# A change to a kernel

A Trainium2 kernel in raw Bass. Each change is traced through the code before it is run; then its result is given, and at the end why.

## The inputs

From the reference program:

~~~python
D_MODEL = 1024
BATCH = 1
SEQ = 2048
DEPTH = 1
DEC_BATCH = 1
DEC_SEQ = 32
PAST_LEN = 2048
CHUNK = 64
POOL_WINDOWS = (2, 4, 8, 16)
N_POOL_GROUPS = 4
POOL_GROUP_DIM = 128
POOL_WIDTH = N_POOL_GROUPS * POOL_GROUP_DIM
POOL_OUT_GROUP = D_MODEL // N_POOL_GROUPS
POOL_BUF = max(POOL_WINDOWS) - 1
N_HEADS = 8
N_KV_HEADS = 2
HEAD_DIM = 64
Q_GROUP = N_HEADS // N_KV_HEADS
ATTN_WIDTH = N_HEADS * HEAD_DIM
KV_WIDTH = N_KV_HEADS * HEAD_DIM
WINDOW = 128
WINDOW_CHUNKS = WINDOW // CHUNK
ROPE_DIM = HEAD_DIM // 4
ROPE_THETA = 500000.0
D_FF = 4 * D_MODEL
RMS_EPS = 1e-6
IN_WIDTH = POOL_WIDTH + ATTN_WIDTH + 2 * KV_WIDTH + 2 * D_MODEL
kernel_name = "hybrid_pool_swa_sink_streaming_step"
_drawn_inputs = setup_inputs
def setup_inputs(seed: int = 0) -> dict:
    key = jax.random.key(seed)
    ks = jax.random.split(key, 20)
    f32 = jnp.float32
    kv_buf = min(WINDOW, PAST_LEN)
    n = lambda k, s, sc: jax.random.normal(k, s, f32) * sc
    return {
        "x_prompt": n(ks[0], (BATCH, SEQ, D_MODEL), 1.0),
        "x_sample": n(ks[1], (DEC_BATCH, DEC_SEQ, D_MODEL), 1.0),
        "cache_k": n(ks[2], (DEPTH, DEC_BATCH, kv_buf, N_KV_HEADS, HEAD_DIM), 1.0),
        "cache_v": n(ks[3], (DEPTH, DEC_BATCH, kv_buf, N_KV_HEADS, HEAD_DIM), 1.0),
        "state_pool": n(ks[4], (DEPTH, DEC_BATCH, POOL_BUF, POOL_WIDTH), 1.0),
        "norm_mix": 1.0 + n(ks[5], (DEPTH, D_MODEL), 0.02),
        "w_in": n(ks[6], (DEPTH, D_MODEL, IN_WIDTH), D_MODEL ** -0.5),
        "sinks": n(ks[7], (DEPTH, N_HEADS), 0.5),
        "w_pool": n(ks[8], (DEPTH, N_POOL_GROUPS, POOL_GROUP_DIM, POOL_OUT_GROUP), POOL_GROUP_DIM ** -0.5),
        "pool_scale": 1.0 + n(ks[9], (DEPTH, D_MODEL), 0.02),
        "w_attn_up": n(ks[10], (DEPTH, ATTN_WIDTH, D_MODEL), ATTN_WIDTH ** -0.5),
        "w_out": n(ks[11], (DEPTH, D_MODEL, D_MODEL), D_MODEL ** -0.5),
        "norm_mlp": 1.0 + n(ks[12], (DEPTH, D_MODEL), 0.02),
        "w_up": n(ks[13], (DEPTH, D_MODEL, D_FF), D_MODEL ** -0.5),
        "w_down": n(ks[14], (DEPTH, D_FF, D_MODEL), D_FF ** -0.5),
        "norm_final": 1.0 + n(ks[15], (D_MODEL,), 0.02),
    }
def setup_inputs(seed=0):
    import zlib
    import numpy as np
    out = dict(_drawn_inputs(seed))
    spreads = {}
    factors = {'sinks': 8.0, 'pool_scale': 6.159, 'norm_mlp': 3.367, 'norm_final': 2.844}
    for name, (base, spread) in spreads.items():
        noise = np.random.default_rng([zlib.crc32(name.encode()), seed]).standard_normal(out[name].shape)
        drawn = base * np.exp(spread * noise) if base else spread * noise
        out[name] = __import__('jax').numpy.asarray(drawn.astype(out[name].dtype))
    for name, factor in factors.items():
        out[name] = (out[name] * factor).astype(out[name].dtype)
    return out
~~~

## The kernel

This version passes the check below. Parts that the changes do not touch are left out, as marked.

~~~python
from contextlib import ExitStack
import numpy as np
import concourse.bass as bass
from concourse import mybir
F32 = mybir.dt.float32
F32R = mybir.dt.float32r
ALU = mybir.AluOpType
ACT = mybir.ActivationFunctionType
AX = mybir.AxisListType.X
P = 128
D = 1024
KD = D // P
SEQ, DEC = 2048, 32
TB = 512
NB = SEQ // TB
CH = 64
# ... lines 17 to 20 left out
KV = 2
G = 4
PBUF = 15
PAST = 2048
CACHE = 128
DFF = 4096
NQ = DFF // D
WIDTH = P * KD
CMAX = TB + DEC
# ... lines 30 to 35 left out
ORD = [0, 4, 1, 5, 2, 6, 3, 7]
# ... lines 37 to 42 left out
PLAN = [MIXER] + [mixer_plan(ORD)] * (NB - 1)
M_MLP = len(MIXER)
M_OUT = M_MLP - KD
UNITS = M_MLP + 2 * KD * NQ
AO_WIDTH = (NJ + 1) * P
RAW = 4
# ... lines 49 to 55 left out
HT = TB // 2
QW = 4 * P
PAIRS = 4
PHASES = 2 * NQ
# ... lines 60 to 63 left out
RING = 8
QUAD = {1: 0, 5: 1, 3: 2, 7: 3, 6: 4, 2: 5, 4: 6}
SUM = {5: 0, 6: 1, 7: 2, 3: 3}
SPLIT_PHASES = (0, 2, 4, 6, 7)
# ... lines 68 to 72 left out
def build(nc, x0, x123, weights, consts, vectors, tables, state_s, kcache_t, vcache, kold, vold,
          y0, y123, k_new, v_new, p_new, k_old_out, v_old_out, ks_new, vs_new, ps_new):
    with ExitStack() as ctx:
# ... lines 76 to 81 left out
        def cols(b):
            return CMAX if b == 0 else TB
# ... lines 84 to 86 left out
        def region(size):
            at = top[0]
            top[0] = at + (size + 31) // 32 * 32
            return at
        def place(name, shape, at, dt=F32):
            return nc.alloc_sbuf_tensor_at(name, shape, dt, offset=at)
        def own(name, shape, dt=F32):
            return place(name, shape, region(4 * int(np.prod(shape[1:]))), dt)
        n7_bytes = 7 * PAIRS * HT * 4
        n_bytes = KD * CMAX * 4
        hT = own("hT", [P, KD, CMAX])
        xT = own("xT", [P, KD, CMAX])
        at_n, at_m = region(2 * n7_bytes), region(2 * n7_bytes)
        at_w, at_r, at_z = region(RING * 2 * QW * 4), region(RAW * WIDTH * 4), region(2 * 8 * HT * 4)
        rms, acc = own("rms", [P, CMAX]), own("acc", [P, CMAX])
# ... lines 102 to 111 left out
        nH, nL = place("nH", [P, KD, CMAX], at_n, F32R), place("nL", [P, KD, CMAX], at_n + n_bytes, F32R)
        n_tail = at_n + 2 * n_bytes
        rope = place("rope", [P, 2, CMAX], n_tail)
        qbuf = place("qbuf", [P, NJ * CMAX], n_tail + 8 * CMAX)
        pr = place("pr", [P, 2, 4 * P], n_tail + 24 * CMAX)
        prT = place("prT", [P, 2, 4 * P], n_tail + 24 * CMAX + 4096)
        n7H, n7L = (place(f"n7{x}", [P, 7, PAIRS, HT], at_n + i * n7_bytes, F32R) for i, x in enumerate("HL"))
        midH, midL = place("midH", [P, KD, CMAX], at_m, F32R), place("midL", [P, KD, CMAX], at_m + n_bytes, F32R)
        m_tail = at_m + 2 * n_bytes
        attH, attL = (place(f"att{x}", [P, NJ, CMAX], m_tail + i * 16 * CMAX, F32R) for i, x in enumerate("HL"))
        vA = place("vA", [P, NT, P], m_tail + 32 * CMAX)
        vS = place("vS", [KEYS_S, P], m_tail + 32 * CMAX + 2048)
        kcT = place("kcT", [P, CH], m_tail + 32 * CMAX + 2560)
        m7H, m7L = (place(f"m7{x}", [P, 7, PAIRS, HT], at_m + i * n7_bytes, F32R) for i, x in enumerate("HL"))
        half_bytes = RING * QW * 4
        wring = place("wring", [P, RING, 2, QW], at_w, F32R)
        wm = [place(f"wm{h}", [P, 2, 2, WIDTH], at_w + h * half_bytes, F32R) for h in range(2)]
        xbs = [place(f"xb{h}", [P, 3, XWMAX], at_w + h * half_bytes) for h in range(2)]
        diffs = [place(f"diff{h}", [P, XWMAX], at_w + h * half_bytes + 12 * XWMAX) for h in range(2)]
        raw = place("raw", [P, RAW, WIDTH], at_r)
        rawq = place("rawq", [P, 2 * RAW, QW], at_r)
        work = place("work", [P, 3, CMAX], at_z)
        sq = place("sq", [P, 2, XWMAX], at_z + 12 * CMAX)
        zt = place("zt", [P, 2, 8, HT], at_z)
        wsum = [place("wsum0", [P, 4, QW], m_tail), place("wsum1", [P, 4, QW], n_tail + 8 * CMAX)]
        wsplit = [place("wsplit0", [P, 3, 2, QW], m_tail + 4 * QW * 4, F32R),
                  place("wsplit1", [P, 3, 2, QW], at_w + half_bytes, F32R)]
        n_split = len(SPLIT_PHASES) * PAIRS
        sums_d = nc.dram_tensor("weight_sums", [PHASES * PAIRS, P, 4, QW], F32, kind="Internal").ap()
# ... lines 141 to 154 left out
        def pview(t, b):
            return t[:, 0:2, 0:CMAX // 2] if b == 0 else t[:, 0:1, 0:TB]
# ... lines 157 to 187 left out
        blocks = range(NB)
        later = range(1, NB)
        norms = [("x", 0)]
        for b in blocks:
            norms += [("h", b)] + ([("x", b + 1)] if b + 1 < NB else []) + [("f", b)]
# ... lines 193 to 196 left out
        s_sq = Signal("squared", [(*n, k) for n in norms for k in range(KD)])
        s_acc = Signal("squares_added", [(*n, k) for n in norms for k in range(1, KD)])
# ... lines 199 to 240 left out
        pairs = [(p,) for p in range(PHASES * PAIRS)]
        split_pairs = [(p,) for (p,) in pairs if p // PAIRS in SPLIT_PHASES]
# ... lines 243 to 245 left out
        out_pairs = [(b, j) for b in later for j in range(PAIRS)]
# ... lines 247 to 249 left out
        ups = [(b, q, j) for b in later for q in range(NQ) for j in range(PAIRS)]
# ... lines 251 to 255 left out
        s_H5, s_L5, s_H2, s_L2 = (Signal(f"hid7_{n}", ups) for n in ("high5", "low5", "high2", "low2"))
        s_add = Signal("down_product_added", [(b, q, j, r) for b in later for q in range(NQ) for j, r in ORDER if r != 2])
        def wait(eng, signal, *item):
            eng.wait_ge(signal.sem, signal.count[item])
        splits = []
        for b in blocks:
            splits += [("mix", b, i) for i in range(M_MLP)]
            if b == 0:
                splits += [("plain", 0, n) for n in range(2 * KD * NQ)]
# ... lines 265 to 268 left out
        at, landed, holder = 0, [0] * (2 * RAW), {}
        for item in splits:
            width = 1 if item[0] == "tok" else 2
            slot = at % (2 * RAW)
# ... lines 273 to 277 left out
            at += width
# ... lines 279 to 285 left out
        for p in range(PHASES * PAIRS):
            landed[p % 2] += 32 if p // PAIRS in SPLIT_PHASES else 16
            set_count[p] = landed[p % 2]
        def is_split(b, t):
            return presplit(t // NT7, ORDER[t % NT7][1])
        def raw_tokens(b, lo, hi):
            return [t for t in range(lo, hi) if t < TOKENS and not is_split(b, t)]
        def ring_slot(b, t):
            return (t + SHIFT[b]) % RING
        def wait_split_low(eng, *item):
            eng.wait_ge(w_low, split_no[item])
        def wait_raw(eng, *item):
            eng.wait_ge(raw_in[raw_at[item]], raw_count[item])
        def unit_width(i):
            return AO_WIDTH if MIXER[i][0] == "ao" else WIDTH
        def unit_row(b, i):
            return MIXER.index(PLAN[b][i])
        def mlp_row(q, down, tile):
            return M_MLP + 2 * KD * q + KD * down + tile
        def plain_row(n):
            return mlp_row(n // 16, n // 8 % 2, ORD[n % 8])
        def base(b):
            return 0 if b == 0 else UNITS + (b - 1) * (M_MLP + TOKENS)
        def wait_product(eng, b, i):
            eng.wait_ge(prod_done, base(b) + i + 1)
        def wait_plain(eng, n):
            eng.wait_ge(prod_done, M_MLP + n + 1)
        def wait_token(eng, b, t):
            eng.wait_ge(prod_done, base(b) + M_MLP + t + 1)
        def hid(q, i):
# ... lines 316 to 328 stand in the diff
        def _(sp):
            def raw_place_free(*item):
                for before in raw_free[item]:
                    wait_split_low(sp, *before)
                    if before[0] == "plain":
                        wait(sp, s_S, before[2] // 2)
            def load_mixer_unit(b, i):
                raw_place_free("mix", b, i)
                w, slot = unit_width(i), raw_at["mix", b, i]
                sp.dma_start(raw[:, slot // 2, 0:w], weights[unit_row(b, i), :, 0:w]).then_inc(raw_in[slot], 16)
            def load_plain_unit(n):
                raw_place_free("plain", 0, n)
                slot = raw_at["plain", 0, n]
                sp.dma_start(raw[:, slot // 2, :], weights[plain_row(n), :, :]).then_inc(raw_in[slot], 16)
            def load_raw_token(b, t):
                raw_place_free("tok", b, t)
                slot = raw_at["tok", b, t]
                ph, (j, r) = t // NT7, ORDER[t % NT7]
                if r in (1, 2, 4):
                    tile, lo = (j + PAIRS, QW) if r == 4 else (j, (r - 1) * QW)
                    src = weights[mlp_row(ph // 2, ph % 2, tile), :, lo:lo + QW]
                else:
                    src = sums_d[ph * PAIRS + j, :, SUM[r], :]
                sp.dma_start(rawq[:, slot, :], src).then_inc(raw_in[slot], 16)
            def load_split_token(b, t):
                ph, (j, r) = t // NT7, ORDER[t % NT7]
                if t >= RING:
                    wait_token(sp, b, t - RING)
# ... lines 357 to 360 left out
                at = SPLIT_PHASES.index(ph) * PAIRS + j
                slot = ring_slot(b, t)
                sp.dma_start(f(wring[:, slot, :, :]), split_d[at, :, SUM[r], :, :]).then_inc(ring_in[slot], 16)
            def load_rope(b):
# ... lines 365 to 367 left out
                if b == 0:
                    sp.dma_start(rope[:, :, TB:CMAX], tables[:, :, SEQ:SEQ + DEC]).then_inc(rope_in, 16)
# ... lines 370 to 387 left out
            for n in range(2 * KD * NQ):
# ... lines 389 to 392 left out
            for b in later:
                for i in range(RAW if b > 1 else 0, M_MLP):
                    load_mixer_unit(b, i)
                if b == 1:
                    for s in range(2):
                        sp.wait_ge(set_out[s], set_count[PHASES * PAIRS - 2 + s])
                ahead = 0
                for t in range(-RING, TOKENS):
# ... lines 401 to 405 left out
                    if b + 1 < NB and 0 <= t < NT7 and t % 3 == 2 and t // 3 < KD:
# ... lines 407 to 410 left out
                    if b + 1 < NB and t == TOKENS - NT7 + 4:
                        wait_token(sp, b, TOKENS - NT7 - 1)
                        load_rope(b + 1)
                    if b + 1 < NB and t in (TOKENS - 16, TOKENS - 12, TOKENS - 8, TOKENS - 4):
# ... lines 415 to 417 left out
        def _(pe):
            def stream(out, b, lhs, rhs, first, last):
                for s, lo, hi in ((0, 0, 272), (1, 272, CMAX)) if b == 0 else ((0, 0, TB),):
# ... lines 421 to 434 left out
            def wait_read(b, i):
                if i < 2:
                    if b == 1:
                        pe.wait_ge(down_added, hid(NQ - 1, KD - 2 + i))
                    if b > 1:
                        wait(pe, s_add, b - 1, NQ - 1, 2 + i, 3)
# ... lines 441 to 470 left out
            def sum_squares(kind, b):
                wait(pe, s_acc, kind, b, KD - 1)
                if (kind, b) == ("x", 0):
                    pe.wait_ge(start, 1)
                if kind == "f" and b + 1 < NB:
# ... lines 476 to 478 left out
                stream(auxA, 0 if (kind, b) in (("x", 0), ("h", 0), ("f", 0)) else 1, ones[:, :], acc, True, True).then_inc(s_sum.sem, 1)
            def transpose_v(b):
# ... lines 481 to 488 left out
                if b == 0:
                    ins = nc.tensor.transpose(auxA[0:DEC, 0, 0:P], work[:, 1, TB:CMAX], ident)
                ins.then_inc(s_vt.sem, 1)
            def scores(b, c):
# ... lines 493 to 499 left out
                for g in range(KV):
# ... lines 501 to 508 left out
                    for pair in range(2):
                        at = pair * P
# ... lines 511 to 513 left out
                        ins = nc.tensor.matmul(bank[:, at:at + P], q, keys[:, :, t * CH:(t + 1) * CH],
# ... lines 515 to 568 left out
            def plain_down(q):
                for i in range(KD):
# ... lines 571 to 581 left out
                    if (q, i) == (NQ - 1, 0):
                        sum_squares("x", 1)
            def token(b, ph, k, kps):
# ... lines 585 to 614 left out
                for kp in kps:
                    if ph == 0 and k in (0, 4):
                        wait(pe, s_gL2 if k == 0 else s_gL5, b, kp)
                    if down and k in (0, 4):
                        wait(pe, s_L5 if k == 0 else s_L2, b, q, kp)
# ... lines 620 to 623 left out
                    ins = nc.tensor.matmul(out, wl, xh, start=False, stop=kp == PAIRS - 1, skip_group_check=True)
                if kps[-1] == PAIRS - 1:
                    ins.then_inc(prod_done, 1)
            def phase(b, ph):
# ... lines 628 to 641 left out
                else:
                    for k in range(6):
                        token(b, ph, k, every)
                    if ph == 2 and b + 1 < NB:
                        sum_squares("x", b + 1)
                for k in range(6, NT7):
                    token(b, ph, k, every)
            for b in blocks:
                for i in range(M_MLP):
                    mixer_product(b, i)
                    between(b, i)
                if b == 0:
                    for q in range(NQ):
                        plain_up(q)
                        plain_down(q)
                else:
                    for ph in range(PHASES):
                        phase(b, ph)
            sum_squares("f", NB - 1)
        @block.scalar
        def _(act):
            def copy(out, in_, scale=1.0):
                return nc.scalar.activation(out, in_, ACT.Copy, scale=scale)
            def split_high(b, i):
                wait_raw(act, "mix", b, i)
                w = unit_width(i)
                copy(wm[HALF[b]][:, i % 2, 0, 0:w], raw[:, raw_at["mix", b, i] // 2, 0:w]).then_inc(w_high, 1)
            def split_high_plain(n):
                wait_raw(act, "plain", 0, n)
                copy(wm[0][:, n % 2, 0, :], raw[:, raw_at["plain", 0, n] // 2, :]).then_inc(w_high, 1)
            def split_high_token(b, t):
                wait_raw(act, "tok", b, t)
# ... lines 674 to 684 stand in the diff
                    wait(act, s_acc, *norms[at - 1], KD - 1)
                nc.scalar.activation(sview(squares(kind, b, k), b if kind != "x" or b == 0 else 1),
                                     sview(src[:, tile_at(kind, b, k), :], b if kind != "x" or b == 0 else 1),
                                     ACT.Square).then_inc(s_sq.sem, 1)
            def root(kind, b):
                wait(act, s_sum, kind, b)
                nc.scalar.activation(sview(inverse(kind), b), pview(auxA, b), ACT.Sqrt, bias=eps,
                                     scale=1.0 / D).then_inc(s_root.sem, 1)
            def gained_high(kind, b, k):
                src, gain = (xT, g_mix) if kind == "x" else (hT, g_mlp)
                copy(nH[:, k, 0:cols(b)], src[:, k, 0:cols(b)], gain[:, k:k + 1]).then_inc(s_nH.sem, 1)
            def exps(b, c):
                wait(act, s_negm, b, c)
                n, w = (KV, KEYS_S) if c == NC else (4, P)
                for i in range(n):
                    at = i % (n // KV) * w
                    nc.scalar.activation(pr[:, c % 2, i * w:(i + 1) * w], auxA[:, i * KV // n, at:at + w], ACT.Exp,
                                         bias=negm[:, i:i + 1], scale=SCALE, accum_out=rsum[:, i:i + 1])
                nc.scalar.activation(esink[:, 0:n], sinkd[:, 0:n], ACT.Exp).then_inc(s_exp.sem, 1)
            def copy_probs(b, c):
                wait(act, s_pt, b, c)
                if c == NC:
                    copy(prT[0:KEYS_S, 0, 0:2 * P], auxB[0:KEYS_S, 1, 0:2 * P]).then_inc(s_ptS.sem, 1)
                else:
                    copy(prT[:, c % 2, :], auxB[:, 1, :]).then_inc(s_ptS.sem, 1)
            def attn_high(b, c):
                wait(act, s_pv, b, c)
                w = DEC if c == NC else CH
# ... lines 713 to 717 left out
            def pooled_high(b, g):
# ... lines 719 to 721 left out
                if b == 0:
                    ins = copy(midH[:, POOLED + g, TB:CMAX], diff[:, XWMAX - DEC:XWMAX])
# ... lines 724 to 729 left out
            def gain_pair(b, m):
                j = m % PAIRS
                if m == 0:
                    wait(act, s_pL, b, G - 1)
                if m < PAIRS and j >= 2:
                    wait(act, s_gL5, b, j - 2)
                to = z(j, 0, 2) if m < PAIRS else z(j, 3, 7, 3)
                copy(to, halves(hT[:, m, 0:TB]), g_mlp[:, m:m + 1]).then_inc(s_g.sem, 1)
            def gain_pair_high(b, m):
                j = m % PAIRS
                if m < PAIRS:
# ... lines 741 to 745 left out
            def step(b, i):
# ... lines 747 to 789 left out
                if i == 6:
# ... lines 791 to 793 left out
                    if b == 1:
                        act.wait_ge(set_out[0], set_count[PHASES * PAIRS - 2])
                    copy(vA[:, :, :], auxA[:, 1, :].rearrange("p (t f) -> p t f", t=NT)).then_inc(s_vA.sem, 1)
                    if b in (0, NB - 1):
# ... lines 798 to 802 left out
                    if b == NB - 1:
# ... lines 804 to 813 left out
                if i == 20 and b in (0, NB - 1):
# ... lines 815 to 819 left out
            def sums_high(p):
                st, split = p % 2, p // PAIRS in SPLIT_PHASES
# ... lines 822 to 827 left out
            def sums_out(p):
                ph = p // PAIRS
                if ph in SPLIT_PHASES:
                    wait(act, s_SL, p)
                    at = SPLIT_PHASES.index(ph) * PAIRS + p % PAIRS
                    act.dma_start(split_d[at], f(wsplit[p % 2][:, :, :, :])).then_inc(set_out[p % 2], 16)
            def sums_step(n):
                if n % 2:
                    sums_out(n // 2)
                    if n // 2 + 1 < PHASES * PAIRS:
                        sums_high(n // 2 + 1)
            def plain_split_ahead(n):
                if n < 2 * KD * NQ:
                    split_high_plain(n)
                else:
                    split_high(1, n - 2 * KD * NQ)
# ... lines 844 to 847 left out
                    plain_split_ahead(n + 2)
                    act.wait_ge(relu_done, hid(q, i))
                    y = work[:, i % 2, :]
                    nc.scalar.activation(midH[:, m, :], y, ACT.Square).then_inc(hid_high, 1)
                    nc.scalar.activation(y, y, ACT.Square).then_inc(hid_sq, 1)
                    if q == 0 and i >= 4:
                        if i == 4:
                            act.wait_ge(x_in, 16)
                        square("x", 1, 2 * i - 8, xT)
                        square("x", 1, 2 * i - 7, xT)
                    sums_step(n)
            def plain_down(q):
                for i in range(KD):
                    n = 16 * q + KD + i
                    wait_plain(act, n)
                    plain_split_ahead(n + 2)
                    if q == NQ - 1:
                        m = ORD[i]
                        gained_high("x", 1, i)
                        if i == 0:
                            root("x", 1)
                        act.wait_ge(down_added, hid(q, i))
                        square("f", 0, i, hT)
                        wait(act, s_sq, "f", 0, i)
                        copy(hT[:, m, :], hT[:, m, :], g_fin[:, m:m + 1]).then_inc(s_fg.sem, 1)
                    sums_step(n)
            def copy_p1(b, q, j):
                if j >= 2:
# ... lines 876 to 881 stand in the diff
            def copy_p5(b, q, j):
                copy(z(j, 3, 4), bank_c(j).unsqueeze(1)).then_inc(s_z2.sem, 1)
            def copy_u2(b, q, j):
                copy(z(j, 0, 1), bank_a(j).unsqueeze(1)).then_inc(s_z0.sem, 1)
            def square_z01(b, q, j):
                wait(act, s_y01, b, q, j)
                nc.scalar.activation(z(j, 0, 2), z(j, 0, 2), ACT.Square).then_inc(s_q01.sem, 1)
            def square_z2(b, q, j):
                wait(act, s_y2, b, q, j)
                nc.scalar.activation(z(j, 3, 4), z(j, 3, 4), ACT.Square).then_inc(s_q2.sem, 1)
            def square_z3(b, q, j):
                wait(act, s_y3, b, q, j)
                nc.scalar.activation(z(j, 6, 7), z(j, 6, 7), ACT.Square).then_inc(s_q3.sem, 1)
            def high5(b, q, j):
                wait(act, s_T2, b, q, j)
                if (b, q, j) == (NB - 1, 0, 0):
                    act.wait_ge(kv_out, 64)
                copy(m7H[:, 0:5, j, :], z(j, 1, 6)).then_inc(s_H5.sem, 1)
            def high2(b, q, j):
                wait(act, s_T4, b, q, j)
                copy(m7H[:, 5:7, j, :], z(j, 6, 8)).then_inc(s_H2.sem, 1)
            def weights_ahead(b, t):
                for n in raw_tokens(b, t + RING, t + RING + 1):
                    split_high_token(b, n)
            def up_step(b, q, k):
                if k == 0:
                    copy_p1(b, q, 0)
                if k == 1:
# ... lines 910 to 933 left out
                if k == 11:
                    square_z2(b, q, 0)
                    square_z01(b, q, 1)
                if k == 12:
                    square_z2(b, q, 1)
                if k == 13:
                    high5(b, q, 0)
                if k == 14:
                    square_z3(b, q, 0)
                    high5(b, q, 1)
                if k == 16:
                    high2(b, q, 0)
                    square_z3(b, q, 1)
                if k == 17:
                    high2(b, q, 1)
                if k == 23:
                    square_z01(b, q, 2)
                if k == 25:
                    square_z2(b, q, 2)
                    square_z01(b, q, 3)
                if k == 26:
                    square_z2(b, q, 3)
                    high5(b, q, 2)
                if k == 27:
                    square_z3(b, q, 2)
                    high5(b, q, 3)
                    high2(b, q, 2)
                    square_z3(b, q, 3)
# ... lines 962 to 967 stand in the diff
                    wait(act, s_sq, "f", b, n)
                    copy(hT[:, m, 0:TB], hT[:, m, 0:TB], g_fin[:, m:m + 1]).then_inc(s_fg.sem, 1)
            def down_step(b, q, k):
                weights_ahead(b, (2 * q + 1) * NT7 + k)
# ... lines 972 to 977 stand in the diff
                if b + 1 < NB:
                    if k == 0:
                        wait(act, s_y3, b, q, 3)
                        root("x", b + 1)
                    if k % 2 and k < 2 * KD:
                        gained_high("x", b + 1, k // 2)
                    if k in (24, 25):
                        split_high(b + 1, k - 24)
                for n, at in enumerate((8, 10, 14, 16, 22, 24, 27, 27)):
                    if k == at:
                        final_square(b, n)
            split_high(0, 0)
            act.wait_ge(vec_in, 16)
            for k in range(KD):
                act.wait_ge(x_first[k], 16)
                gained_high("x", 0, k)
            split_high(0, 1)
            for k in range(KD):
                square("x", 0, k, xT)
            act.wait_ge(start, 1)
            for b in blocks:
                for i in range(M_MLP):
                    step(b, i)
                if b == 0:
                    root("h", 0)
                    sums_high(0)
                    for q in range(NQ):
# ... lines 1005 to 1007 left out
                for q in range(NQ):
# ... lines 1009 to 1014 left out
            root("f", NB - 1)
            for part in range(KD // 2):
                store_y(NB - 1, part)
            for part in range(KD // 2):
                act.wait_ge(y_out[part], 16 * NB)
# ... lines 1020 to 1022 left out
        def _(dve):
# ... lines 1024 to 1042 left out
            def add_square(kind, b, k):
                wait(dve, s_sq, kind, b, k)
                n = cols(b)
                if k == 1:
                    tt(acc[:, 0:n], squares(kind, b, 0)[:, 0:n], squares(kind, b, 1)[:, 0:n], ALU.add).then_inc(s_acc.sem, 1)
                elif k > 1:
                    wait(dve, s_acc, kind, b, k - 1)
                    tt(acc[:, 0:n], acc[:, 0:n], squares(kind, b, k)[:, 0:n], ALU.add).then_inc(s_acc.sem, 1)
# ... lines 1051 to 1066 left out
            def final(b, k):
                stt(out=hT[:, k, 0:cols(b)], in0=hT[:, k, 0:cols(b)], scalar=g_fin[:, k:k + 1],
                    in1=acc[:, 0:cols(b)], op0=ALU.mult, op1=ALU.mult).then_inc(s_y.sem, 1)
            def rotate(b, i):
                n = cols(b)
                q, partner = work[:, i % 2, :], work[:, 2, :]
                if i == 0:
                    wait(dve, s_tab, b)
                    if b == 1:
                        dve.wait_ge(set_out[1], set_count[PHASES * PAIRS - 1])
# ... lines 1077 to 1080 left out
                if i == NJ:
                    by_chunk = lambda ap: ap[:, 0:TB].rearrange("p (t s n) -> p t s n", s=2, n=CH)
                    ins = tt(k_chunks, by_chunk(q), by_chunk(partner), ALU.add)
                    if b == 0:
                        ins = tt(kT[:, 2 * K_HALF:], q[:, TB:CMAX], partner[:, TB:CMAX], ALU.add)
                else:
                    by_chunk = lambda ap: ap[:, 0:TB].rearrange("p (c n) -> p c n", c=NC)
                    ins = tt(qC[:, :, i, :], by_chunk(q), by_chunk(partner), ALU.add)
                    if b == 0:
                        ins = tt(qS[:, i, :], q[:, TB:CMAX], partner[:, TB:CMAX], ALU.add)
                ins.then_inc(s_q.sem, 1)
                wait(dve, s_q, b, i)
            def row_max(b, c):
# ... lines 1094 to 1097 left out
                if b == 0 and c == 0:
                    link(nc.vector.tensor_scalar(sc[:, :, :, CH:P], sc[:, :, :, CH:P], MASKED, None, ALU.add))
# ... lines 1100 to 1102 left out
            def norm_probs(b, c):
                wait(dve, s_exp, b, c)
                n, w = (KV, KEYS_S) if c == NC else (4, P)
                link(tt(den[:, 0:n], rsum[:, 0:n], esink[:, 0:n], ALU.add))
# ... lines 1107 to 1109 left out
            def attn_low(b, c):
                wait(dve, s_aH, b, c)
                w = DEC if c == NC else CH
                at = slice(c * CH, c * CH + w)
                low(attL[:, :, at], auxB[:, 0, 0:NJ * w].rearrange("p (j n) -> p j n", j=NJ),
                    attH[:, :, at]).then_inc(s_aL.sem, 1)
            def xp_out(b, m):
# ... lines 1117 to 1120 left out
                src, to = pview(prod[m % 2], b), xbs[1 - HALF[b]][:, m % 3, :]
                if b == 0:
                    tt(to[:, 16:16 + 272], src[:, 0, :], rms[:, 0:272], ALU.mult)
                    tt(to[:, 16 + 272:XW], src[:, 1, 0:240], rms[:, 272:TB], ALU.mult)
                    ins = tt(to[:, XWMAX - DEC:XWMAX], src[:, 1, 240:272], rms[:, TB:CMAX], ALU.mult)
                else:
                    ins = tt(to[:, 16:XW], src[:, 0, :], rms[:, 0:TB], ALU.mult)
                ins.then_inc(s_xb.sem, 1)
            def scale_gate(b, kind, m, to):
                tt(sview(to, b), pview(prod[m % 2 if kind == "gp" else 0], b), sview(rms, b),
                   ALU.mult).then_inc(s_gz.sem, 1)
            def gate_pool(b, m):
                wait(dve, s_pp, b, m)
                wait(dve, s_gp, b, m)
                h = sview(hT[:, m, :], b)
                stt(out=h, in0=h, scalar=1.0, in1=pview(auxB, b), op0=ALU.add, op1=ALU.mult).then_inc(s_pool.sem, 1)
            def merge(b, i, m):
                n = cols(b)
                wait(dve, s_ga, b, m)
                t = work[:, m % 2, :]
                stt(out=sview(t, b), in0=sview(t, b), scalar=1.0, in1=pview(prod[i % 2], b),
                    op0=ALU.add, op1=ALU.mult).then_inc(s_gat.sem, 1)
                wait(dve, s_gat, b, m)
                wait(dve, s_pool, b, m)
                stt(out=hT[:, m, 0:n], in0=hT[:, m, 0:n], scalar=p_scale[:, m:m + 1], in1=t[:, 0:n],
                    op0=ALU.mult, op1=ALU.add).then_inc(s_mrg.sem, 1)
            def gain_pair(b, m):
                j, pos = m % PAIRS, ORD.index(m)
# ... lines 1149 to 1155 stand in the diff
                tt(z(j, 4, 5), z(j, 3, 4), z(j, 0, 1), ALU.subtract).then_inc(s_gT3.sem, 1)
                wait(dve, s_gT3, b, j)
                stt(out=z(j, 5, 6), in0=z(j, 4, 5), scalar=-1.0, in1=z(j, 1, 2), op0=ALU.mult,
# ... lines 1159 to 1165 stand in the diff
                kind, m = PLAN[b][i]
                n = cols(b)
                if kind == "ao":
                    gate_pool(b, m)
                wait_product(dve, b, i)
                if i == NJ + 1:
                    v = work[:, m % 2, :]
                    tt(sview(v, b), pview(prod[i % 2], b), sview(rms, b), ALU.mult).then_inc(s_vn.sem, 1)
                if kind == "xp":
                    xp_out(b, m)
                if kind == "gp":
                    if b > 0:
                        dve.wait_ge(y_out[m // 2], 16 * b)
                    scale_gate(b, kind, m, hT[:, m, :])
                if kind == "ga":
                    scale_gate(b, kind, m, work[:, m % 2, :])
                if kind == "ao":
                    merge(b, i, m)
                if kind == "out":
                    tt(sview(hT[:, m, :], b), sview(xT[:, m, :], b), pview(prod[i % 2], b), ALU.add).then_inc(s_h.sem, 1)
                if b > 0 and i == 0:
                    link(nc.vector.tensor_copy(k_before, k_halves[:, 1, TB // 2 - CH:TB // 2]))
                if i == 6:
                    wait(dve, s_vA, b)
                    if b > 0:
                        link(nc.vector.tensor_copy(vB[CH:P, 0, :], vB[CH:P, NT, :]))
                    nc.vector.tensor_copy(vB[0:CH, 0:NT, :], vA[0:CH, :, :])
                    nc.vector.tensor_copy(vB[CH:P, 1:NT + 1, :], vA[CH:P, :, :]).then_inc(s_vB.sem, 1)
# ... lines 1194 to 1204 left out
                if kind == "out" and b == 0:
                    gained_low("h", b, m)
                    add_square("h", b, m)
# ... lines 1208 to 1224 left out
            def sums_low(n):
                p = n // 2
                if n % 2 == 0 and p // PAIRS in SPLIT_PHASES:
                    wait(dve, s_SH, p)
                    low(wsplit[p % 2][:, :, 1, :], wsum[p % 2][:, 0:3, :], wsplit[p % 2][:, :, 0, :]).then_inc(s_SL.sem, 1)
            def plain_split_ahead(n):
                if n < 2 * KD * NQ:
                    split_low_plain(n)
                else:
                    split_low(1, n - 2 * KD * NQ)
            def plain_up(q):
                for i in range(KD):
# ... lines 1237 to 1248 left out
                    if q == 0 and i >= 4:
                        add_square("x", 1, 2 * i - 8)
                        add_square("x", 1, 2 * i - 7)
                    sums_low(n)
            def plain_down(q):
                for i in range(KD):
                    m, n = ORD[i], 16 * q + KD + i
                    wait_plain(dve, n)
                    tt(sview(hT[:, m, :], 0), sview(hT[:, m, :], 0), pview(prod[i % 2], 0), ALU.add).then_inc(down_added, 1)
                    plain_split_ahead(n + 2)
                    if q == NQ - 1:
# ... lines 1260 to 1264 left out
                        if i >= 2:
                            add_square("f", 0, i - 1)
                        if i == KD - 1:
                            add_square("f", 0, i)
                    sums_low(n)
            def add_cb(b, q, j):
                wait(dve, s_z0, b, q, j)
                tt(z(j, 0, 2), z(j, 0, 2), banks_cb(j), ALU.add).then_inc(s_t1.sem, 1)
# ... lines 1273 to 1276 left out
            def add_u3(b, q, j):
                wait(dve, s_z2, b, q, j)
                tt(z(j, 3, 4), z(j, 3, 4), bank_a(j).unsqueeze(1), ALU.add).then_inc(s_t2.sem, 1)
# ... lines 1280 to 1294 left out
            def sum_T4(b, q, j):
                wait(dve, s_q3, b, q, j)
                wait(dve, s_T2, b, q, j)
                tt(z(j, 7, 8), z(j, 6, 7), z(j, 5, 6), ALU.add).then_inc(s_T4.sem, 1)
# ... lines 1299 to 1301 left out
            def low2(b, q, j):
                wait(dve, s_H2, b, q, j)
                low(m7L[:, 5:7, j, :], z(j, 6, 8), m7H[:, 5:7, j, :]).then_inc(s_L2.sem, 1)
# ... lines 1305 to 1356 left out
                    weights_ahead(b, 2 * q * NT7 + k)
                    relu_z2(b, q, k - 22)
                    return
                if k == 26:
                    sum_T13(b, q, 2)
                    relu_z3(b, q, 2)
                    sum_T2(b, q, 2)
                if k == 27:
                    sum_T13(b, q, 3)
                    relu_z3(b, q, 3)
                    sum_T2(b, q, 3)
                    low5(b, q, 2)
                    sum_T4(b, q, 2)
                    low5(b, q, 3)
                    sum_T4(b, q, 3)
                    low2(b, q, 2)
                    low2(b, q, 3)
                weights_ahead(b, 2 * q * NT7 + k)
            def add_product(b, q, j, r):
                m = j if r in (1, 6, 3) else j + PAIRS
                h = hT[:, m, 0:TB] if r == 3 else hT[:, m, HT:TB] if r in (1, 4) else hT[:, m, 0:HT]
                if r == 3:
                    wait(dve, s_add, b, q, j, 6)
                    tt(halves(h), halves(h), banks_cb(j), ALU.add).then_inc(s_add.sem, 1)
                else:
                    tt(h, h, bank_c(j) if r == 5 else bank_a(j), ALU.add).then_inc(s_add.sem, 1)
            def down_step(b, q, k):
                j, r = ORDER[k]
# ... lines 1385 to 1392 stand in the diff
                    if k == 1:
                        invert("x", b + 1)
                    if k % 2 == 0 and 2 <= k <= 2 * KD:
                        gained_low("x", b + 1, k // 2 - 1)
                    if k == 19:
                        scale_angles(b + 1)
# ... lines 1399 to 1405 stand in the diff
                gained_low("x", 0, k)
            split_low(0, 1)
            for k in range(KD):
                add_square("x", 0, k)
            nc.vector.tensor_scalar(nsink[:, :], vec[:, 4 * KD:4 * KD + 6], -1.0, None, ALU.mult)
            for b in blocks:
                for i in range(M_MLP):
                    step(b, i)
                if b == 0:
                    invert("h", 0)
                    for q in range(NQ):
                        plain_up(q)
                        plain_down(q)
                    continue
                for q in range(NQ):
                    for k in range(NT7):
                        wait_token(dve, b, 2 * q * NT7 + k)
                        up_step(b, q, k)
                    for k in range(NT7):
                        wait_token(dve, b, (2 * q + 1) * NT7 + k)
                        down_step(b, q, k)
            invert("f", NB - 1)
            wait(dve, s_r, "f", NB - 1)
            for k in range(KD):
                final(NB - 1, k)
        @block.gpsimd
        def _(pool):
            tt = nc.gpsimd.tensor_tensor
# ... lines 1434 to 1437 left out
            def sum_weights(p):
# ... lines 1439 to 1449 left out
                tt(s[:, 3, :], a12, s[:, 1, :], ALU.add).then_inc(s_S.sem, 1)
# ... lines 1451 to 1458 left out
            for b in blocks:
                w = XWMAX if b == 0 else XW
                xb, diff = xbs[1 - HALF[b]], diffs[1 - HALF[b]]
                if b > 0:
                    wait(pool, s_r, "f", b - 1)
                    for k in range(KD):
                        n = cols(b - 1)
                        wait(pool, s_fg, b - 1, k)
                        tt(hT[:, k, 0:n], hT[:, k, 0:n], acc[:, 0:n], ALU.mult).then_inc(s_y.sem, 1)
                for g in range(G):
                    x = xb[:, g % 3, :]
                    wait(pool, s_xb, b, g)
                    if b > 0:
                        wait(pool, s_carry, b - 1, g)
                    link(nc.gpsimd.tensor_copy(x[:, 0:16], carry[:, g, :]) if b > 0 else nc.gpsimd.memset(x[:, 0:16], 0.0))
                    if b == 0:
                        link(nc.gpsimd.tensor_copy(x[:, XW:XW + 16], state[:, g, :]))
                        link(nc.gpsimd.tensor_copy(carry_s[:, g, :], x[:, XWMAX - 16:XWMAX]))
                    nc.gpsimd.tensor_copy(carry[:, g, :], x[:, XW - 16:XW]).then_inc(s_carry.sem, 1)
                    src = x
                    for s in range(g + 1):
                        lo, dst = 2 ** (s + 1) - 1, sq[:, s % 2, :]
                        link(tt(dst[:, lo:w], src[:, lo:w], src[:, lo - 2 ** s:w - 2 ** s], ALU.add))
                        src = dst
                    link(nc.gpsimd.tensor_scalar(diff[:, 16:w], src[:, 16:w], 1.0 / 2 ** (g + 1), None, ALU.mult))
                    if b == 0:
                        link(tt(diff[:, 16:32], src[:, 16:32], head_scale[:, g, :], ALU.mult))
                    tt(diff[:, 16:w], diff[:, 16:w], x[:, 16:w], ALU.subtract).then_inc(s_p.sem, 1)
                    wait(pool, s_pH, b, g)
                    ins = tt(midL[:, POOLED + g, 0:TB], diff[:, 16:XW], f(midH[:, POOLED + g, 0:TB]), ALU.subtract)
# ... lines 1489 to 1494 stand in the diff
                    for p in range(PHASES * PAIRS):
                        sum_weights(p)
def constants():
    eye = np.eye(P, dtype=np.float32)
    head = np.stack([1.0 / np.minimum(np.arange(16) + 1, 2 ** (g + 1)) for g in range(G)]).astype(np.float32)
    consts = np.concatenate([eye, np.tile(head.reshape(1, -1), (P, 1))], axis=1)
    half = ROT // 2
    inv = (np.float32(500000.0) ** (-np.arange(0, 2 * half, 2, dtype=np.float32) / np.float32(2 * half))).astype(np.float32)
    pos = np.concatenate([np.arange(SEQ), PAST + np.arange(DEC)]).astype(np.float32)
    angle = (pos[None, :] * inv[:, None]).astype(np.float32).astype(np.float64)
    tables = np.zeros((P, 2, SEQ + DEC), np.float32)
    tables[:, 0, :] = 1.0
    for at in range(0, P, half):
        if at % HD < 2 * half:
            tables[at:at + half, 0, :] = np.cos(angle)
            tables[at:at + half, 1, :] = np.sin(angle) * (-1 if at % HD == 0 else 1)
    return consts, tables
def unit_layout(w_in, w_pool, w_attn_up, w_out, w_up, w_down):
    def tile(w, cols):
        rows = w.shape[0] // P
        return w[:, cols].reshape(rows, P, P).transpose(1, 0, 2).reshape(P, rows * P)
    def cols(at):
        return np.arange(at, at + P)
    q0, k0 = G * P, G * P + NJ * KV * HD
    gp0 = k0 + 2 * P
    ga0 = gp0 + D
    pooled = w_pool.transpose(1, 0, 2).reshape(P, 2 * G * P)
# ... lines 1522 to 1533 left out
    for kind, m in MIXER:
        parts = [make[kind](m)] + ([make["pool"](m)] if kind == "ao" else [])
        units.append(np.concatenate(parts + [np.zeros((P, WIDTH - sum(p.shape[1] for p in parts)), np.float32)], axis=1))
    for q in range(NQ):
# ... lines 1538 to 1544 left out
def kernel(x_prompt, x_sample, cache_k, cache_v, state_pool, norm_mix, w_in, sinks, w_pool, pool_scale,
# ... lines 1546 to 1560 left out
    arrays = {
        "x0": feature_major(np.concatenate([xp[:TB], xs])),
        "x123": np.stack([feature_major(xp[b * TB:(b + 1) * TB]) for b in range(1, NB)]),
# ... lines 1564 to 1570 left out
    outs = {"y0": (P, KD, CMAX), "y123": (NB - 1, P, KD, TB), "k_new": (P, P), "v_new": (P, P), "p_new": (P, G, 16),
# ... lines 1572 to 1579 left out
    rest = [token_major(got["y123"][b]) for b in range(NB - 1)]
# ... lines 1581 to 1587 left out
~~~

## The check

Each version is built for the chip and then run in the instruction-level simulator with its race detector on. The run must end, and the outputs must be finite and agree with the reference within bounds. A version can fail by a data race, a semaphore race, a deadlock, NaN or inf, wrong values, a read of memory that it has not written, or a refusal by the build. The simulator fills memory that was never written with NaN and refuses most reads of bytes that still belong to an earlier tile.

## Change 1, to the kernel above

~~~diff
--- before.py
+++ after.py
@@ -316,13 +316,19 @@
             return 8 * q + i + 1
         def inverse(kind):
             return acc if kind == "f" else rms
+        sq_out = place("sq_out", [P, 2, TB], m_tail)
+        sq_down = place("sq_down", [P, 2, TB], at_z)
+        def pool_adds(kind, b):
+            return (kind == "h" and b > 0) or (kind == "x" and b > 1) or (kind == "f" and 0 < b < NB - 1)
         def squares_bank(kind, b):
-            return (kind == "h" and b > 0) or (kind == "x" and b > 1) or (kind == "f" and b > 0)
+            return kind == "f" and b == NB - 1
         def squares(kind, b, k):
             if (kind, b) == ("x", 0):
                 return hT[:, k, :]
             if squares_bank(kind, b):
                 return acc if k == 0 else auxA[:, 1, :]
+            if pool_adds(kind, b):
+                return acc if k == 0 else (sq_out if kind == "h" else sq_down)[:, k % 2, :]
             return sq[:, k % 2, :]
         block = ctx.enter_context(nc.Block())
         @block.sync
@@ -674,11 +680,13 @@
                 copy(wring[:, ring_slot(b, t), 0, :], rawq[:, raw_at["tok", b, t], :]).then_inc(w_high, 1)
             def square(kind, b, k, src):
                 at = norms.index((kind, b))
-                if squares_bank(kind, b):
+                if squares_bank(kind, b) or pool_adds(kind, b):
                     if k == 0:
                         wait(act, s_sum, *norms[at - 1])
-                    if k >= 2:
+                    if squares_bank(kind, b) and k >= 2:
                         wait(act, s_acc, kind, b, k - 1)
+                    if pool_adds(kind, b) and k >= 3:
+                        wait(act, s_acc, kind, b, k - 2)
                 elif at and k >= 2:
                     wait(act, s_acc, kind, b, max(1, k - 2))
                 elif at:
@@ -876,6 +884,8 @@
                     wait(act, s_L2, b, q, j - 2)
                 elif q > 0:
                     wait(act, s_L2, b, q - 1, j + 2)
+                    if (q, j) == (1, 0) and b + 1 < NB:
+                        wait(act, s_acc, "x", b + 1, KD - 1)
                 else:
                     wait(act, s_gL5, b, j + 2)
                 copy(z(j, 1, 2), bank_a(j).unsqueeze(1)).then_inc(s_z1.sem, 1)
@@ -962,6 +972,8 @@
                     high2(b, q, 3)
             def final_square(b, n):
                 m = FK[n]
+                if n == 0:
+                    wait(act, s_L2, b, NQ - 1, PAIRS - 1)
                 wait(act, s_add, b, NQ - 1, m % PAIRS, 3 if m < PAIRS else 4)
                 square("f", b, n, hT)
                 if b + 1 < NB:
@@ -972,6 +984,7 @@
                 if q == 0 and b + 1 < NB and k % 3 == 2 and k // 3 < KD:
                     if k == 2:
                         act.wait_ge(x_in, 16 + 128 * b)
+                        wait(act, s_L2, b, q, PAIRS - 1)
                     square("x", b + 1, k // 3, xT)
                 if q < NQ - 1:
                     return
@@ -1149,7 +1162,6 @@
                 wait(dve, s_g, b, m)
                 if m < PAIRS:
                     tt(z(j, 2, 3), z(j, 1, 2), z(j, 0, 1), ALU.subtract).then_inc(s_gT1.sem, 1)
-                    add_square("h", b, pos)
                     wait(dve, s_gH2, b, j)
                     low(n7L[:, 0:2, j, :], z(j, 1, 3), n7H[:, 0:2, j, :]).then_inc(s_gL2.sem, 1)
                     return
@@ -1159,7 +1171,6 @@
                     op1=ALU.subtract).then_inc(s_gT2.sem, 1)
                 wait(dve, s_gT2, b, j)
                 tt(z(j, 7, 8), z(j, 6, 7), z(j, 5, 6), ALU.add).then_inc(s_gT4.sem, 1)
-                add_square("h", b, pos)
                 wait(dve, s_gH5, b, j)
                 low(n7L[:, 2:7, j, :], z(j, 3, 8), n7H[:, 2:7, j, :]).then_inc(s_gL5.sem, 1)
             def step(b, i):
@@ -1385,8 +1396,6 @@
                 if r != 2:
                     add_product(b, q, j, r)
                 weights_ahead(b, (2 * q + 1) * NT7 + k)
-                if q == 0 and b + 1 < NB and k % 3 == 0 and 1 < k // 3 <= KD:
-                    add_square("x", b + 1, k // 3 - 1)
                 if q < NQ - 1:
                     return
                 if b + 1 < NB:
@@ -1399,7 +1408,7 @@
                     if k in (25, 26):
                         split_low(b + 1, k - 25)
                 for n, at in ((1, 11), (2, 15), (3, 17), (4, 23), (5, 25), (6, 27), (7, 27)):
-                    if k == at:
+                    if k == at and b == NB - 1:
                         add_square("f", b, n)
             split_low(0, 0)
             for k in range(KD):
@@ -1489,6 +1498,13 @@
                     if b == 0:
                         ins = tt(midL[:, POOLED + g, TB:CMAX], diff[:, XWMAX - DEC:XWMAX], f(midH[:, POOLED + g, TB:CMAX]), ALU.subtract)
                     ins.then_inc(s_pL.sem, 1)
+                if b > 0:
+                    for norm in (("h", b), ("x", b + 1), ("f", b)) if b + 1 < NB else (("h", b),):
+                        for k in range(1, KD):
+                            wait(pool, s_sq, *norm, k)
+                            if k > 1:
+                                wait(pool, s_acc, *norm, k - 1)
+                            tt(acc[:, 0:TB], acc[:, 0:TB], squares(*norm, k), ALU.add).then_inc(s_acc.sem, 1)
                 if b == 0:
                     wait_product(pool, 0, M_OUT - 1)
                     pool.wait_ge(kv_out, 32)
~~~

### Trace

1. The diff, hunk by hunk.
 - Hunk 1 adds `sq_out` ([P,2,512] at `m_tail`), `sq_down` ([P,2,512] at `at_z`) and `pool_adds`. It narrows `squares_bank` to the last f norm.
 - Hunk 2 (scalar `square`) changes the waits: a Pool norm waits `s_sum` at k=0, and `s_acc` of k-2 from k=3.
 - Hunk 3 makes `copy_p1` at (q,j)=(1,0) wait for `s_acc` of x(b+1), k=7.
 - Hunk 4 makes `final_square` n=0 wait for `s_L2(b,3,3)`.
 - Hunk 5 makes the first x square wait for `s_L2(b,0,3)`.
 - Hunks 6 to 9 remove the DVE `add_square` calls for h, x and f in blocks 1 to 3, keeping f of block 3.
 - Hunk 10 adds Pool loops over h, x, f that read `squares` and update `acc`.

2. Legality. Pool reads `acc` and `sq_out` or `sq_down`, all SBUF. The Trainium skill's PSUM page says GpSimd cannot touch PSUM, and `auxA[:, 1, :]` is now used only for f of block 3, which DVE adds. Each new tensor is 4096 bytes inside an existing region, so no space is added. Every plane is 512 wide, and these norms belong to blocks of 512 columns.

3. Does `s_acc` get increments out of order from two engines? The norms run x0,h0,x1,f0,h1,x2,f1,h2,x3,f2,h3,f3. DVE increments through f0, Pool from h1 to h3, DVE again for f3. The h1 square k=0 executes `wait(act, s_sum, *norms[at - 1])`, the sum of f0, and that sum follows `s_acc` f0 k=7. Pool's h1 k=1 needs `s_sq` h1. The handover to f3 is the same, through the sum of h3. Each count therefore has one origin.

4. Can a plane be overwritten before Pool reads it? k=0 goes to `acc`, k=1 to plane 1, k=2 to plane 0. k=3 waits for add 1, and k=7 waits for add 5, whose plane is also 1. Pool's k>1 waits for its own previous add, which covers the read-after-write on `acc`. Both reuses are ordered.

5. Can Pool block everyone? In block 1 Pool finishes four pooled groups, then waits for h1, x2, f1. Squares of x2 wait `s_sum` of h1, which needs only Pool's h1 adds. `copy_p1(b,1,0)` needs x2's add 7, after the square at down k=23, earlier on the scalar queue. f1's k=0 needs x2's sum, issued in phase 2. Pool reaches block 2's `wait(pool, s_r, "f", b - 1)` only after finishing f1. No cycle appears.

6. `sq_out`. `m_tail` = `at_m` + 34816; `m7L` starts at `at_m` + 28672, so `sq_out` is bytes 6144 to 10239 of `m7L`: row 1 pairs 2,3 and row 2 pairs 0,1. It also covers the front of `attH`. The out products follow all ao products on PE, and MATMULs complete in program order, so attention reads are over when `s_h` exists. The later writer is `low5(b,0,0)`, which touches row 2 pair 0. Hidden activations need the h norm's `rms`, which needs `s_sum` and hence Pool's add 7; the relu lines that would show it are left out. This is a plausible closure, not a printed one.

7. `sq_down` for x. It is 4096 bytes, `zt[:,0,0:4,:]`, the lines `z(j,0..3)` of even pairs. Before the first square the scalar engine waits `s_L2(b,0,3)`, and DVE issued low5 and low2 of pair 2 ahead of it; VectorE is strict FIFO, and low2 of pair 2 has its own `s_L2` increment inside that count. The low2 chain also passes through `s_H2`, so high5 and high2 of pair 2 precede it on the scalar engine. Afterwards the first writer is `copy_p1(b,1,0)` at up k=0, which now waits for Pool's add 7. Later DVE writes follow scalar copies of that trip. Closed by hunk 3.

8. `sq_down` for f, start. `final_square` n=0 at down k=8 waits `s_L2(b,3,3)`, so pairs of the last up phase are drained. x's use of the planes ended before q=1. The start is ordered.

9. `sq_down` for f, end. Squares n=6 and n=7 are issued at `at` = 27, the last token, into plane 0 (bytes 0 to 2047) and plane 1 (2048 to 4095). But `work` is also placed at `at_z`, with 2176 bytes per plane: `work[:,0,:]` is bytes 0 to 2175 and `work[:,1,:]` is 2176 to 4351. The next block's `rotate` uses `q, partner = work[:, i % 2, :], work[:, 2, :]` from i=0. What holds those writes until Pool has read n=6 and n=7?

10. Follow it for b=1. PE finishes phase 7 and runs `mixer_product(2, 0)`; the main loop has no `sum_squares("f", 1)` before it, and `between(2, 0)` comes after. The printed part of `wait_read` waits `s_add(1, NQ-1, 2, 3)`, a DVE product, not `s_acc`. DVE then does `wait_product(dve, 2, 0)`; `rotate` waits `s_tab` at i=0, given by `scale_angles` at down k=19. None of these implies Pool's f adds 6 and 7. Formerly DVE itself performed `add_square("f", b, n)` at k=27, from `auxA`, outside `work`; that order went with hunk 9, and hunk 3's protection covers only x. The scalar engine's own square of n=7 waits only for add 5.

11. Could a left-out line close it? The bodies of `mixer_product`, `between` and `rotate`'s scaling are left out, as is part of the scalar `step`. If a root of f came ahead of the first `work` write, Pool would be ordered. The printed DVE path shows no such wait, and Pool's next `wait(pool, s_r, "f", b - 1)` orders Pool behind others, not others behind Pool.

12. Removed DVE waits on `s_sq`. For h, the scalar reads `hT` and DVE later writes it in the down adds; the h norm's sum and root lie between. For f, `hT` is next written by DVE at gp, after `y_out`. For x, only `xT` is read. These lose nothing visible.

13. Ranking. Values, counts and operand rules close. The open fault is step 9: Pool's reads of `sq_down` for f against the next block's `work` writes at the same bytes, first met between blocks 1 and 2. A data race there is the forecast, with the left-out lines as the remaining way to a pass.

Verdict before the run: it fails with a data race (chance of passing: 42 in 100).

### Result

The version failed with a data race.

~~~text
RaceCondition: Single-core race (core 0)
WRITE(work_90) without proper synchronization with prior op READ(sq_down_98) which is Pool instruction #241, but this WRITE is only synchronized with Pool instructions through #240.
Prior Instruction I-30918 :  PL TensorTensor wait:S[squares_added]>=47 out=[dt.float32@acc_52_set:[[544, 128], [1, 512]]] in=[dt.float32@acc_52_set:[[544, 128], [1, 512]], dt.float32@sq_down_98_set:[[1024, 128], [1, 512]]] op=AluOpType.add  update:S[squares_added]++1
Current Instruction I-22692 : ACT Activation out=[dt.float32@work_90_set:[[1632, 128], [1, 512]]] in=[dt.float32@prod0_set:[[1024, 128], [1, 512]], 0, 1, 0] func=ActivationFunctionType.Copy  update:S[qk_copied]++1
~~~

## Trying a fix

Step 9 found this fault. The Pool add waiting for 47 is `f` of block 1, k=6, reading `sq_down` plane 0; the overwriting instruction is the scalar `qk_copied` copy into `work`. Scalar must await add 7 before block 2's first `step`, and likewise before block 3's.

~~~diff
--- before.py
+++ after.py
@@ -1010,4 +1010,6 @@
             act.wait_ge(start, 1)
             for b in blocks:
+                if b > 1:
+                    wait(act, s_acc, "f", b - 1, KD - 1)
                 for i in range(M_MLP):
                     step(b, i)
~~~

Add 7 follows add 6 on Pool, so one wait covers both planes before the scalar copies into `work`. Squares 6 and 7 stand earlier on the scalar queue and Pool's last adds need nothing later, so no cycle should form. DVE's writes into those planes likely follow the `qk_copied` count. The remaining risk is a second race the first hid, chiefly around `sq_out`, whose closure rests partly on left-out lines. Chance of passing: 82 in 100.

The patched version passed the check.

The run confirms that one wait, added before the first `step` of blocks 2 and 3, clears the reported race and builds no deadlock; the patched version was not run on a chip. It cures the fault and keeps every part of change 1. It gives up any overlap of the scalar engine's first step with Pool's last two adds. That DVE's writes follow `qk_copied` was a guess at left-out lines.

## Why change 1 failed

The rule that decides the case is the message's: a write must be ordered after an earlier read of the same bytes. The scalar engine's own wait before its last square reached only two adds back. In the passing kernel the same copy was harmless, because the squares of f1 went to `acc` and `auxA[:, 1, :]`, outside `work`. The Trainium skill's architecture overview says engines run in parallel and unsynchronised access to the same memory is a real hazard, so the values on a chip could be wrong too.

The trace in hindsight. Steps 9 and 10 decided it, down to "waits only for add 5". The trace followed `rotate` on DVE; the reported writer is the scalar engine's Copy into `work`, whose line is left out, so the pair is right in bytes and reader but not in writer.

Step 2 has a slip: "`auxA[:, 1, :]` is now used only for f of block 3". `copy(vA[:, :, :], auxA[:, 1, :]...` also reads it; the words hold for squares only.

Step 6 rested on left-out relu lines, and step 7 on the unprinted `z`. The patched version keeps `sq_out`, the x planes and their waits, and it passed, so both closed in the simulator.

To carry over. When an added consumer on another engine reads a buffer laid over existing scratch, check its last reads of the loop against the next iteration's first writer of those bytes on every engine; here the producer's k-2 wait left the final two adds uncovered.
